# Transformer layer with convolution, gated linear attention and block-split feed-forward products

A Trainium2 kernel in Tile, and a series of changes to it. Each change is traced through the code, then its result is given.

The kernel normalises `x`, forms convolution and gated linear attention features, projects them with `w_out`, and runs a convolved feed-forward layer whose matrix products are built from sums of blocks. Most fp32 operands are split into a high and a low F32R part, and TensorE sums three products per pair in PSUM, where `psp` offers four slots of 4 KiB per partition. While `feature_chunk` multiplies, it pops closures from the list `between`, so the attention steps of a head are issued between matmuls. The last section sums block products into the eight `y` tiles and PSUM banks, scales each row by `rstd_of`, adds the residual and stores the rows. Waits between engines come from tracked reads and writes of tiles, and `keep` pins the code order of some instructions.

## The inputs

The reference program's inputs, by name, type and shape:

~~~text
x: float32 [1, 1024, 1024]
norm_mix_pre: float32 [1, 1024]
norm_mix_post: float32 [1, 1024]
norm_ffn_pre: float32 [1, 1024]
norm_ffn_post: float32 [1, 1024]
w_in: float32 [1, 1024, 3104]
conv_a: float32 [1, 3, 512]
gate_up_fwd: float32 [1, 16, 256]
gate_bias_fwd: float32 [1, 256]
gate_up_bwd: float32 [1, 16, 256]
gate_bias_bwd: float32 [1, 256]
gla_head_norm: float32 [1, 128]
w_out: float32 [1, 1024, 1024]
w_up: float32 [1, 1024, 5632]
conv_ffn: float32 [1, 3, 5632]
w_down: float32 [1, 2816, 1024]
~~~

## The kernel

This version passes the check below. Parts that the changes do not touch are left out, as marked.

~~~python
from contextlib import ExitStack
import concourse.bass as bass
import concourse.tile as tile
from concourse import mybir
from concourse.masks import make_identity
from concourse._compat import with_exitstack
F32 = mybir.dt.float32
F32R = mybir.dt.float32r
I32 = mybir.dt.int32
AF = mybir.ActivationFunctionType
ALU = mybir.AluOpType
PSUM = bass.MemoryType.PSUM
DRAM = bass.MemoryType.DRAM
P = 128
D = 1024
L = 1024
KT = D // P
NT = L // P
HALF = 512
HEADS = 4
DK = 64
DV = 128
CH = 64
NC = L // CH
RANK = 16
FF = 2816
NFC = FF // P
EPS = 1e-6
O_GB, O_GC, O_GV, O_Q, O_K, O_V, O_GO, O_LR = 0, 512, 1024, 1536, 1792, 2048, 2560, 3072
VR = 544
VH = VR // 2
NQ = NFC // 2
NG = -(-NFC // 4)
N_IDLE = 26
# ... lines 35 to 55 left out
):
# ... lines 57 to 63 left out
    edge = ctx.enter_context(tc.tile_pool(name="edge", bufs=1, side="right"))
    edge.tile([P, 56], F32, tag="fill", name="fill_r")
    cpool = ctx.enter_context(tc.tile_pool(name="cpool", bufs=1))
    actp = ctx.enter_context(tc.tile_pool(name="actp", bufs=4))
    ypool = ctx.enter_context(tc.tile_pool(name="ypool", bufs=8))
    wpool = ctx.enter_context(tc.tile_pool(name="wpool", bufs=6))
    rawp = ctx.enter_context(tc.tile_pool(name="rawp", bufs=3))
    psp = ctx.enter_context(tc.tile_pool(name="psp", bufs=4, space=PSUM))
    dramp = ctx.enter_context(tc.tile_pool(name="dramp", bufs=8, space=DRAM))
    def ps_tile(name):
        return psp.tile([P, 1024], F32, tag="ps", name=name)
    def act_tile(name):
        return actp.tile([P, KT, HALF], F32R, tag="act", name=name)
    wu_d = dramp.tile([P, 4, 4, HALF], F32, tag="wud", name="wud", bufs=1)
    wu_p = {c: dramp.tile([P, 4, 4, P], F32, tag="wup", name=f"wup{c}", bufs=2) for c in (4, 5)}
    wd_d = [dramp.tile([P, 4, HALF], F32, tag="wdd", name=f"wdd{q}", bufs=NQ) for q in range(NQ)]
    def row_tile(name):
        return ypool.tile([P, D], F32, tag="y", name=name)
    def up_begin(k, tile, after):
        t = [tile(f"wu{k}{x}").rearrange("p (a n) -> p a n", a=2) for x in "gv"]
        for c, w in zip((0, FF), t):
            if after is not None:
                nc.gpsimd.tensor_copy(w[:, 0, 0:1], after)
            load = nc.gpsimd.dma_start(out=w, in_=w_up[:, k::4, c : c + HALF])
        loads.append(load)
        return t
    def block_sums(ag, av):
        nc.gpsimd.tensor_add(av[:, 1], av[:, 0], av[:, 1])
        nc.gpsimd.tensor_sub(av[:, 0], ag[:, 0], av[:, 0])
        nc.gpsimd.tensor_sub(ag[:, 0], av[:, 1], ag[:, 0])
        nc.gpsimd.tensor_sub(ag[:, 1], ag[:, 1], ag[:, 0])
    def up_end(k, ag, av):
        block_sums(ag, av)
        nc.gpsimd.dma_start(out=wu_d[:, 1:3, k, :], in_=av)
        nc.gpsimd.dma_start(out=wu_d[:, 0:4:3, k, :], in_=ag)
    def pair_begin(c, tile, after):
        t = [tile(f"wp{c}{x}") for x in "gv"]
        for o, w in zip((c, NFC + c), t):
            if after is not None:
                nc.gpsimd.tensor_copy(w[:, 0:1], after)
            v = w.rearrange("p (k n) -> p k n", n=P)
            for ks in (slice(0, 4), slice(4, KT)):
                load = nc.gpsimd.dma_start(out=v[:, ks], in_=w_up[:, ks, o * P : (o + 1) * P])
        loads.append(load)
        return [w.rearrange("p (a n) -> p a n", a=2) for w in t]
    def pair_end(c, ag, av):
        block_sums(ag, av)
        nc.gpsimd.dma_start(out=wu_p[c][:, 1:3].rearrange("p a k n -> p a (k n)"), in_=av)
        nc.gpsimd.dma_start(out=wu_p[c][:, 0:4:3].rearrange("p a k n -> p a (k n)"), in_=ag)
    def down_begin(q, tile, after):
        w1, w2 = (tile(f"wd{2 * q + i}r") for i in range(2))
        for i, w in enumerate((w1, w2)):
            if after is not None:
                nc.gpsimd.tensor_copy(w[:, 0:1], after)
            load = nc.gpsimd.dma_start(out=w, in_=w_down[(2 * q + i) * P : (2 * q + i + 1) * P, :])
        loads.append(load)
        return w1, w2
    def down_end(q, w1, w2):
        lo, hi = slice(0, HALF), slice(HALF, D)
        nc.gpsimd.tensor_sub(w1[:, lo], w1[:, hi], w1[:, lo])
        nc.gpsimd.tensor_sub(w1[:, hi], w2[:, hi], w1[:, hi])
        nc.gpsimd.tensor_sub(w2[:, hi], w2[:, hi], w1[:, lo])
        nc.gpsimd.tensor_sub(w2[:, lo], w2[:, lo], w2[:, hi])
        for i, w in enumerate((w1, w2)):
            nc.gpsimd.dma_start(out=wd_d[q][:, 2 * i : 2 * i + 2, :].rearrange("p a t -> p (a t)"), in_=w)
    def border_tile(name):
        return wpool.tile([P, D], F32R, tag="w", name=name).bitcast(F32)
# ... lines 131 to 133 left out
    def side(tile=row_tile, after=None, ahead=0):
        if jobs:
            begin, end, i = jobs.pop(0)
            begun.append((end, i, begin(i, tile, after)))
        while len(begun) > ahead:
            end, i, t = begun.pop(0)
            with tc.issue_after(loads[-1].ins) if ahead else ExitStack():
                end(i, *t)
    NPB = 21
    eps = cpool.tile([P, 1], F32, tag="eps", name="eps")
    prm = cpool.tile([P, P + NPB], F32, tag="prm", name="prm")
    ident = cpool.tile([P, P], F32, tag="ident", name="ident")
    make_identity(nc, ident)
    nc.vector.memset(eps, EPS)
    small = ctx.enter_context(tc.tile_pool(name="small", bufs=4))
    small.tile([P, 32], F32, tag="fill", name="fill_l", bufs=1)
    pinned = [False]
    def keep(ins):
        return tc.keep_in_program_order(ins) if pinned[0] else ins
    def rstd_of(ss, width, rest=None):
        n = ss.shape[1]
        v = small.tile([P, n], F32, tag=f"rv{n}", name="rv")
        a = small.tile([P, n], F32, tag=f"rs{n}", name="rs")
        t = small.tile([P, n], F32, tag=f"rt{n}", name="rt")
        bias = eps[:, 0:1] if rest is None else rest
        keep(nc.scalar.activation(a, ss, AF.Ln, bias=bias, scale=1.0 / width))
        keep(nc.vector.tensor_scalar(v, ss, 1.0 / width, bias, op0=ALU.mult, op1=ALU.add))
        keep(nc.scalar.activation(a, a, AF.Exp, scale=-0.5))
        if n == 1:
            keep(nc.vector.scalar_tensor_tensor(t, a, v[:, 0:1], a, op0=ALU.mult, op1=ALU.mult))
        else:
            nc.vector.tensor_mul(t, a, a)
            nc.vector.tensor_mul(t, t, v)
        keep(nc.vector.tensor_scalar(t, t, -0.5, 1.5, op0=ALU.mult, op1=ALU.add))
        keep(nc.vector.tensor_mul(a, a, t))
        return a
    def gain_tile(pool, g, name, bufs):
        t = pool.tile([P, D], F32, tag=name, name=name, bufs=bufs)
        nc.sync.dma_start(out=t, in_=g[0:1, :].broadcast_to([P, D]))
        return t
    def split_weight(raw, shape, name, pool=None, tag="w"):
        pool = pool or wpool
        hi = pool.tile(shape, F32R, tag=tag, name=name + "h")
        lo = pool.tile(shape, F32R, tag=tag, name=name + "l")
        nc.scalar.copy(hi, raw)
        nc.vector.tensor_sub(lo, raw, hi.bitcast(F32))
        return hi, lo
    def load_cols(pieces, name):
        n = sum(w for _, _, w in pieces)
        raw = rawp.tile([P, KT, n], F32, tag="raw", name=name + "r")
        o = 0
        for src, c0, w in pieces:
            nc.sync.dma_start(out=raw[:, :, o : o + w], in_=src[:, :, c0 : c0 + w])
            o += w
        return split_weight(raw, [P, KT, n], name)
    def act_table(name):
        tc.keep_in_program_order(nc.scalar.preload_act_table_set(name))
    def feature_chunk_halves(w, act, name, apart=False):
        wh, wl = w
        ps = ps_tile(name)
        for hf in range(2):
# ... lines 195 to 198 left out
            for k in range(KT):
                keep(nc.tensor.matmul(o, wh[:, k, :], xh[:, k, :], start=(k == 0), stop=False))
                keep(nc.tensor.matmul(o, wh[:, k, :], xl[:, k, :], start=False, stop=False))
                keep(nc.tensor.matmul(o, wl[:, k, :], xh[:, k, :], start=False, stop=(k == KT - 1)))
                if k == KT // 2 - 1:
                    yield
            yield ps
    between = []
    def feature_chunk(w, act, name):
        wh, wl = w
        ps = ps_tile(name)
        o = [ps[:, hf * HALF : (hf + 1) * HALF] for hf in range(2)]
        for k in range(KT):
            for a, wt in ((0, wh), (1, wh), (0, wl)):
                for hf in range(2):
                    nc.tensor.matmul(o[hf], wt[:, k, :], act[hf][a][:, k, :], start=(k == 0 and wt is wh and a == 0),
                                     stop=(k == KT - 1 and wt is wl))
            if between:
                between.pop(0)()
        return ps
    def transpose_steps(h, act, t, name, parts=1):
        hi, lo = act[t // 4]
        sl = slice((t % 4) * P, (t % 4 + 1) * P)
        pieces = []
        for i in range(parts):
            ks = slice(i * KT // parts, (i + 1) * KT // parts)
            ps = ps_tile(f"{name}_{i}")[:, 0 : D // parts].rearrange("p (k t) -> p k t", t=P)
            for k in range(ks.start, ks.stop):
                keep(nc.tensor.transpose(ps[:, k - ks.start, :], h[:, k * P : (k + 1) * P], ident))
            pieces.append((ks, ps))
        yield
        for ks, ps in pieces:
            keep(nc.scalar.copy(hi[:, ks, sl], ps))
        yield
        for ks, ps in pieces:
            keep(nc.vector.tensor_sub(lo[:, ks, sl], ps, hi[:, ks, sl].bitcast(F32)))
    def transpose_split(h, act, t, name, parts=1):
        for _ in transpose_steps(h, act, t, name, parts):
            pass
    hT = [(act_tile(f"hTh{i}"), act_tile(f"hTl{i}")) for i in range(2)]
    mix = ExitStack()
    gp = mix.enter_context(tc.tile_pool(name="gp", bufs=1))
    V = [gp.tile([P, HEADS * DV], F32, tag=f"V{t}", name=f"V{t}") for t in range(NT)]
    lrT = gp.tile([96, L], F32R, tag="lrT", name="lrT")
    yT = [None] * KT
    def swish_gate(h):
        w = load_cols([(w_in, O_GO + h * P, P)], f"go{h}")
        ps = feature_chunk(w, hT, f"pgo{h}")
        yT[4 + h] = ypool.tile([P, L], F32, tag="y", name=f"yT{4 + h}")
        nc.scalar.activation(yT[4 + h], ps, AF.Silu)
    act_table("natural_log_exp_and_others")
    with ExitStack() as n1:
        np_ = n1.enter_context(tc.tile_pool(name="np", bufs=2))
        xts = [np_.tile([P, D], F32, tag="x", name=f"x{t}", bufs=4) for t in range(NT)]
        lr96 = np_.tile([P, NT, 96], F32R, tag="lr96", name="lr96", bufs=1)
        def load_x(t):
            nc.sync.dma_start(out=xts[t], in_=x[t * P : (t + 1) * P, :])
        def load_vr(i):
            pool = rawp if i < 3 else np_
            raw = pool.tile([P, 2, VR], F32, tag="raw", name=f"vr{i}r", bufs=3 if i < 3 else 1)
            nc.sync.dma_start(out=raw[:, :, 0:512], in_=w_in[:, 2 * i : 2 * i + 2, O_V : O_V + 512])
            nc.sync.dma_start(out=raw[:, :, 512:VR], in_=w_in[:, 2 * i : 2 * i + 2, O_LR : O_LR + 32])
            return raw
# ... lines 262 to 268 left out
        stk = np_.tile([P, 2, P], F32, tag="stk", name="stk", bufs=1)
# ... lines 270 to 277 left out
        def vr_tiles(i):
            pool = wpool if i < 3 else np_
            return [pool.tile([P, 2, VR], F32R, tag="w", name=f"vr{i}{c}") for c in "hl"]
        vrw = [vr_tiles(i) for i in range(4)]
        def split_hi(i):
            keep(nc.scalar.copy(vrw[i][0], vraw[i]))
        def split_lo(i):
            keep(nc.vector.tensor_sub(vrw[i][1], vraw[i], vrw[i][0].bitcast(F32)))
        def norm_stats(t):
            hs[t] = h = np_.tile([P, D], F32, tag="h", name=f"h{t}")
            ss = small.tile([P, 1], F32, tag="ss", name=f"ss{t}")
            keep(nc.scalar.activation(h, xts[t], AF.Square, accum_out=ss))
            return rstd_of(ss, D)
        def norm_scale(t, rs, parts=1):
            for i in range(parts):
                r = slice(i * D // parts, (i + 1) * D // parts)
                keep(nc.vector.scalar_tensor_tensor(hs[t][:, r], xts[t][:, r], rs[:, 0:1], g1[:, r],
                                                    op0=ALU.mult, op1=ALU.mult))
        def proj_v(t, order):
# ... lines 297 to 299 left out
            for j, (k, i) in enumerate(order):
                wh, wl = vrw[k // 2]
                a, w = ((th, wh), (tl, wh), (th, wl))[i]
                for n in range(2):
                    keep(nc.tensor.matmul(ps[:, n * 512 : n * 512 + VH], a[:, k, sl],
                                          w[:, k % 2, n * VH : (n + 1) * VH],
                                          start=(j == 0), stop=(j == 3 * KT - 1)))
                yield
            nc.scalar.copy(V[t][:, 0:VH], ps[:, 0:VH])
            nc.scalar.copy(V[t][:, VH:512], ps[:, 512 : 512 + 512 - VH])
            lr = ps[:, 512 + 512 - VH : 512 + VH]
            z = lr96[:, t, :]
# ... lines 312 to 314 left out
        def take(it, n):
            for _ in range(n):
                next(it, None)
        pinned[0] = True
        idle = ps_tile("idle")[:, 0:P]
        for _ in range(N_IDLE):
            keep(nc.tensor.transpose(idle, ident, ident))
        rs = norm_stats(0)
        norm_scale(0, rs, 2)
        split_hi(0)
        split_lo(0)
# ... lines 326 to 343 left out
        order = [(k, i) for i in (0, 2, 1) for k in range(KT)]
        for t in range(1, NT):
            pv = proj_v(t, order)
            if t == 1:
                take(pv, 12)
            if t + 2 < NT:
                norm_scale(t + 2, norm_stats(t + 2))
            if t + 1 < NT:
                transpose_split(hs[t + 1], hT, t + 1, f"tx{t + 1}")
            if t + 3 < NT:
                load_x(t + 3)
            take(pv, 25)
# ... lines 356 to 365 left out
        pt = ps_tile("plr")
        for t in range(NT):
            nc.tensor.transpose(pt[0:96, t * P : (t + 1) * P], lr96[:, t, :].bitcast(F32), ident)
        nc.vector.tensor_copy(lrT, pt[0:96, :])
    def ffn_tap(t, r):
        return prm[:, t * 44 + r : t * 44 + r + 1]
    def conv_tap(t, r):
        return prm[:, 132 + t * 4 + r : 132 + t * 4 + r + 1]
    g_head = prm[:, 144:145]
    def gate_bias(h):
        return prm[:, 145 + h : 146 + h]
    up_raw = gp.tile([32, HEADS, P], F32, tag="upraw", name="upraw")
    up96 = gp.tile([96, HEADS, P], F32R, tag="up96", name="up96")
# ... lines 379 to 385 left out
    mask = gp.tile([P, 2, CH], I32, tag="mask", name="mask")
    rst = gp.tile([P, NC, CH], F32, tag="rst", name="rst")
    rstv = rst.rearrange("p c i -> p (c i)")
    Am = gp.tile([P, 2, HALF], F32, tag="Am", name="Am")
    mtmp = Am.rearrange("p a i -> p (a i)")[:, 0 : 2 * CH].rearrange("p (a i) -> p a i", a=2)
    nc.gpsimd.memset(mtmp, 1.0)
    for hf in range(2):
        r = slice(hf * CH, (hf + 1) * CH)
        nc.gpsimd.affine_select(out=mtmp[r, 0, :], in_=mtmp[r, 0, :], pattern=[[1, CH]], base=0,
                                channel_multiplier=-1, compare_op=ALU.is_ge, fill=0.0)
        nc.gpsimd.affine_select(out=mtmp[r, 1, :], in_=mtmp[r, 1, :], pattern=[[-1, CH]], base=0,
                                channel_multiplier=1, compare_op=ALU.is_ge, fill=0.0)
    nc.vector.tensor_copy(mask, mtmp)
    nc.gpsimd.memset(rst, 1.0)
    nc.gpsimd.memset(rst[0:DK, :, 0:1], 0.0)
    nc.gpsimd.memset(rst[DK:P, :, CH - 1 : CH], 0.0)
    nc.gpsimd.memset(Am, 0.0)
    units = ExitStack()
    mp = units.enter_context(tc.tile_pool(name="mp", bufs=1, side="right"))
    def unit(tag, name, dt=F32, bufs=1):
        return mp.tile([P, L], dt, tag=tag, name=name, bufs=bufs)
    S = mp.tile([P, NC, DV], F32, tag="S", name="S")
    nc.vector.memset(S[0:DK, 0, :], 0.0)
    nc.vector.memset(S[DK:P, NC - 1, :], 0.0)
    last_act = [None]
    def gla_head(h):
        w = load_cols([(w_in, O_Q + h * DK, DK), (w_in, O_K + h * DK, DK)], f"qk{h}")
        ps = feature_chunk(w, hT, f"pqk{h}")
        qd = unit("qd", f"qd{h}", bufs=2)
        kd = unit("kd", f"kd{h}")
        nc.scalar.activation(qd[0:DK], ps[0:DK], AF.Copy, scale=DK ** -0.5)
        nc.scalar.activation(qd[DK:P], ps[0:DK], AF.Copy, scale=DK ** -0.5)
        nc.vector.tensor_copy(kd[0:DK], ps[DK:P])
        nc.scalar.copy(kd[DK:P], ps[DK:P])
        yield
        pg = ps_tile(f"pg{h}")
        for hf in range(2):
            nc.tensor.matmul(pg[:, hf * HALF : (hf + 1) * HALF], up96[:, h, :], lrT[:, hf * HALF : (hf + 1) * HALF],
                             start=True, stop=True)
        m = unit("m", f"m{h}")
        cum = unit("cum", f"cum{h}")
        nc.scalar.activation(cum, pg, AF.Abs, bias=gate_bias(h))
        nc.vector.tensor_scalar(m, pg, gate_bias(h), 0.0, op0=ALU.add, op1=ALU.min)
        nc.scalar.activation(cum, cum, AF.Exp, scale=-1.0)
        nc.scalar.activation(cum, cum, AF.Ln, bias=1.0)
        nc.vector.tensor_sub(m, m, cum)
        nc.vector.tensor_tensor_scan(cum[0:DK], rstv[0:DK], m[0:DK], 0.0, op0=ALU.mult, op1=ALU.add)
        nc.vector.tensor_tensor_scan(cum[DK:P, ::-1], rstv[DK:P, ::-1], m[DK:P, ::-1], 0.0, op0=ALU.mult, op1=ALU.add)
        cl = small.tile([P, NC], F32, tag="cl", name=f"cl{h}")
        dec = small.tile([P, NC], F32, tag="dec", name=f"dec{h}")
# ... lines 436 to 438 left out
        s = 1.0 / 16.0
        nc.scalar.activation(dec, cl, AF.Exp, scale=s)
        kin = unit("kin", f"kin{h}")
        nc.scalar.activation(m, cum, AF.Exp, scale=s)
        nc.scalar.activation(kin, cum, AF.Exp, scale=-s)
        nc.vector.tensor_sub(cumv, cl.unsqueeze(2).to_broadcast([P, NC, CH]), cumv)
        nc.scalar.activation(cum, cum, AF.Exp, scale=s)
        nc.vector.tensor_mul(qd, qd, m)
        nc.vector.tensor_mul(kin, kin, kd)
        nc.vector.tensor_mul(cum, cum, kd)
        yield
        A = gp.tile([P, HALF], F32, tag="A", name=f"A{h}")
        tiles = {}
        def decayed():
            pk = ps_tile(f"pko{h}")
            for t in range(NT):
                nc.tensor.transpose(pk[:, t * P : (t + 1) * P], cum[:, t * P : (t + 1) * P], ident)
            tiles["koT"] = unit("koT", f"koT{h}")
            nc.scalar.copy(tiles["koT"], pk)
        def scores(i):
            if i == 0:
                tiles["sc"] = ps_tile(f"sc{h}")
            sc = tiles["sc"]
            for c in range(4 * i, 4 * i + 4):
                r = slice((c % 2) * CH, (c % 2 + 1) * CH)
                tk = slice(c * CH, (c + 1) * CH)
                for d in range(2):
                    dr = slice(d * DK, (d + 1) * DK)
                    o0 = d * HALF + (c // 2) * CH
                    nc.tensor.matmul(sc[r, o0 : o0 + CH], kin[dr, tk], qd[dr, tk], start=True, stop=True)
            if i == 3:
                for d in range(2):
                    nc.vector.copy_predicated(
                        Am[:, d, :].rearrange("p (c i) -> p c i", i=CH),
                        mask[:, d : d + 1, :].to_broadcast([P, NC // 2, CH]),
                        sc[:, d * HALF : (d + 1) * HALF].rearrange("p (c i) -> p c i", i=CH))
                nc.vector.tensor_add(A, Am[:, 0, :], Am[:, 1, :])
        def states(i):
            b = i // 2
            if i % 2 == 0:
                tiles["kv"] = ps_tile(f"kv{h}_{b}")
            kv = tiles["kv"]
            for c8 in range(4 * (i % 2), 4 * (i % 2) + 4):
                t = b * 4 + c8 // 2
                par = c8 % 2
                r = slice(par * CH, (par + 1) * CH)
                o0 = par * HALF + (c8 // 2) * DV
                nc.tensor.matmul(kv[:, o0 : o0 + DV], tiles["koT"][r, t * P : (t + 1) * P], V[t][r, h * DV : (h + 1) * DV],
                                 start=True, stop=True)
            if i % 2 == 0:
                return
            kvv = kv.rearrange("p (a i d) -> p a i d", a=2, d=DV)
            for par in range(2):
                lo_c = b * 8 + par
                n = 4 if lo_c + 6 + 1 <= NC - 1 else 3
                nc.scalar.copy(S[0:DK, lo_c + 1 : lo_c + 1 + 2 * n - 1 : 2, :], kvv[0:DK, par, 0:n, :])
                i0 = 1 if lo_c == 0 else 0
                c0 = lo_c + 2 * i0
                n = 4 - i0
                last_act[0] = nc.scalar.copy(S[DK:P, c0 - 1 : c0 - 1 + 2 * n - 1 : 2, :], kvv[DK:P, par, i0:4, :])
            if b == 1:
                scan()
        def step_f(c):
            nc.vector.scalar_tensor_tensor(S[0:DK, c + 1, :], S[0:DK, c, :], dec[0:DK, c : c + 1], S[0:DK, c + 1, :],
                                           op0=ALU.mult, op1=ALU.add)
        def step_b(c):
            nc.vector.scalar_tensor_tensor(S[DK:P, c - 1, :], S[DK:P, c, :], dec[DK:P, c : c + 1], S[DK:P, c - 1, :],
                                           op0=ALU.mult, op1=ALU.add)
        def scan():
            for c in range(1, 8):
                step_f(c)
            for i in range(8, 15):
                step_b(NC + 6 - i)
                step_f(i)
            for c in range(7, 0, -1):
                step_b(c)
        between.insert(0, decayed)
        if h == 0:
            between.append(lambda: None)
        for group in (((states, 0), (states, 1)), ((states, 2), (states, 3)), [(scores, i) for i in range(4)]):
            between.append(lambda group=group: [step(i) for step, i in group])
        yield
        po = ps_tile(f"po{h}")
        for inner in (True, False):
            for c in range(NC) if inner else (c for g in range(0, NC, 4) for c in (g, g + 2, g + 1, g + 3)):
                t, par = divmod(c, 2)
                o0 = par * HALF + t // 2 * DV
                o = po[t % 2 * CH : (t % 2 + 1) * CH, o0 : o0 + DV]
                if inner:
                    r = slice(par * CH, (par + 1) * CH)
                    nc.tensor.matmul(o, A[r, t * CH : (t + 1) * CH], V[t][r, h * DV : (h + 1) * DV],
                                     start=t < 2, stop=False, skip_group_check=True)
                else:
                    nc.tensor.matmul(o, qd[:, c * CH : (c + 1) * CH], S[:, c, :], start=False, stop=True,
                                     skip_group_check=True)
        on = unit("sq", f"on{h}")
        ov = on.rearrange("p (t d) -> p t d", d=DV)
        ss = small.tile([P, NT], F32, tag="ssh", name=f"ssh{h}")
        with tc.high_priority() if h == 0 else ExitStack():
            nc.scalar.activation(on, po, AF.Square)
            nc.vector.reduce_sum(out=ss, in_=ov, axis=mybir.AxisListType.X)
            rs = rstd_of(ss, DV)
            nc.vector.tensor_mul(ov, po.rearrange("p (t d) -> p t d", d=DV), rs.unsqueeze(2).to_broadcast([P, NT, DV]))
        yield
        def outputs():
            pt = ps_tile(f"pot{h}")
            ptv = pt.rearrange("p (a b c i) -> p a b c i", b=2, c=2, i=CH)
            for s in range(NT):
                nc.tensor.transpose(ptv[:, s % 4, :, s // 4, :], on[:, s * P : (s + 1) * P], ident)
            nc.vector.scalar_tensor_tensor(yT[4 + h], pt, g_head, yT[4 + h], op0=ALU.mult, op1=ALU.mult)
        if h + 1 < HEADS:
            between.append(outputs)
        else:
            outputs()
    def conv_tile(j, last):
        w = load_cols([(w_in, O_GC + j * P, P)], f"gc{j}")
        ps = feature_chunk(w, hT, f"pgc{j}")
        c = unit("cc", f"c{j}")
        nc.scalar.copy(c, ps)
        yield
        w = load_cols([(w_in, O_GV + j * P, P)], f"gv{j}")
        ps = feature_chunk(w, hT, f"pgv{j}")
        nc.vector.tensor_mul(c, c, ps)
        u = unit("cu", f"u{j}")
        nc.scalar.activation(u, c, AF.Copy, scale=conv_tap(1, j))
        nc.vector.scalar_tensor_tensor(u[:, 1:L], c[:, 0 : L - 1], conv_tap(0, j), u[:, 1:L], op0=ALU.mult, op1=ALU.add)
        nc.vector.scalar_tensor_tensor(u[:, 0 : L - 1], c[:, 1:L], conv_tap(2, j), u[:, 0 : L - 1],
                                       op0=ALU.mult, op1=ALU.add)
        yield
        w = load_cols([(w_in, O_GB + j * P, P)], f"gb{j}")
        yT[j] = ypool.tile([P, L], F32, tag="y", name=f"yT{j}")
        if last:
            pinned[0] = True
            for i, ps in enumerate(feature_chunk_halves(w, hT, f"pgb{j}", True)):
                if i % 2:
                    r = slice(i // 2 * HALF, (i // 2 + 1) * HALF)
                    nc.vector.tensor_mul(yT[j][:, r], u[:, r], ps[:, r])
            pinned[0] = False
        else:
            nc.vector.tensor_mul(yT[j], u, feature_chunk(w, hT, f"pgb{j}"))
    def conv_steps():
        for j in range(4):
            yield from conv_tile(j, j == 3)
            yield
# ... lines 583 to 610 left out
    w2p = ffn.enter_context(tc.tile_pool(name="w2p", bufs=4))
    def act2_tile(name, shape=(P, KT, HALF)):
        return act2.tile(list(shape), F32R, tag="act2", name=name)
    def split(hi, lo, src):
        nc.scalar.copy(hi, src)
        nc.vector.tensor_sub(lo, src, hi.bitcast(F32))
    cvp = ffn.enter_context(tc.tile_pool(name="cvp", bufs=3))
    korder = [4, 5, 6, 7, 0, 1, 2, 3]
    def piece(tag, name):
        if tag in ("w", "r"):
            return (w2p if tag == "w" else cvp).tile([P, D], F32R, tag=tag, name=name)
        return unit(tag, name, F32R, 2 if tag == "qd" else 1)
    homes = [("qd", "kd"), ("m", "cum"), ("kin", "koT"), ("qd", "r"), ("r", "r"), ("S",), ("w", "sq"), ("cc", "cu")]
    wo = {}
    for k, home in zip(korder, homes):
        raw = rawp.tile([P, D], F32, tag="raw", name=f"wo{k}r")
        nc.sync.dma_start(out=raw, in_=w_out[k * P : (k + 1) * P, :])
        if len(home) == 1:
            both = mp.tile([P, 2, D], F32R, tag=home[0], name=f"wo{k}")
# ... lines 630 to 635 left out
    def split_y(hf):
        for k in korder:
            split(yS[hf][0][:, k, :], yS[hf][1][:, k, :], yT[k][:, hf * HALF : (hf + 1) * HALF])
    x2d = [dramp.tile([P, D], F32, tag="x2d", name=f"x2d{t}") for t in range(NT)]
    ep = ExitStack()
    op = ep.enter_context(tc.tile_pool(name="op", bufs=1))
    gpost = gain_tile(op, norm_mix_post, "gpost", 1)
    g2 = gain_tile(op, norm_ffn_pre, "g2", 1)
    hn = [None] * NT
    normed = [None] * NT
    def behind(t):
        stack = ExitStack()
        for ins in normed[t]:
            stack.enter_context(tc.issue_after(ins.ins))
        return stack
    def w_out_tile(t):
        x2 = row_tile(f"x2_{t}")
        nc.sync.dma_start(out=x2, in_=x[t * P : (t + 1) * P, :])
        ps = ps_tile(f"pw{t}")
        yh, yl = yS[t // 4]
        sl = slice((t % 4) * P, (t % 4 + 1) * P)
        for i, k in enumerate(korder):
            wh, wl = wo[k]
# ... lines 659 to 666 left out
        ss = small.tile([P, 1], F32, tag="ss", name=f"ssy{t}")
# ... lines 668 to 672 left out
        ss = small.tile([P, 1], F32, tag="ss", name=f"ssx{t}")
# ... lines 674 to 714 left out
    def w_tile(name, shape):
        n_w[0] += 1
        pool = wpool if n_w[0] % 10 < 6 else w2p
        return pool.tile(shape, F32R, tag="w", name=name)
    def product(o, a, b, start):
        (ah, al), (bh, bl) = a, b
        for k in range(4):
            for q, (w, m) in enumerate(((ah, bh), (ah, bl), (al, bh))):
                nc.tensor.matmul(o, w[:, k, :], m[:, k, :], start=start and k == 0 and q == 0, stop=k == 3 and q == 2,
                                 skip_group_check=True)
    def spare_tile(name):
        return w_tile(name, [P, D]).bitcast(F32)
    n_raw = [0]
    N_R = 2
    def raw_tile(shape, name, ring=2):
        n_raw[0] += 1
        if ring == 2 and n_raw[0] % 6 >= 3:
            return cvp.tile(shape, F32, tag="r", name=name)
        return rawp.tile(shape, F32, tag="raw", name=name)
    def load(shape, src, name, ring=2):
        raw = raw_tile(shape, name, ring)
        nc.sync.dma_start(out=raw, in_=src)
        return raw
    def load_gate(c, ring=2):
        return load([P, KT, P], w_up[:, :, c * P : (c + 1) * P], f"ug{c}r", ring)
    def split_gate(c, rg):
        h, l = (w_tile(f"ug{c}{x}", [P, KT, P]) for x in "hl")
        split(h, l, rg)
        return (h[:, 0:4], l[:, 0:4]), (h[:, 4:8], l[:, 4:8])
    def split_sums(c, z, name):
        h, l = (w_tile(f"us{c}{name}{x}", [P, 2, 4, P]) for x in "hl")
        split(h, l, z)
        return (h[:, 0], l[:, 0]), (h[:, 1], l[:, 1])
    def split_last(c, rv):
        w = w_tile(f"uv{c}", [P, 2, 4, P])
        split(w[:, 0], w[:, 1], rv)
        return w[:, 0], w[:, 1]
    pair = {}
    N_EARLY, N_DRAM = 4, 6
    def begin_sums(c, ring=2):
        t = pair.setdefault(c, {})
        g = wu_d[:, :, :, c * P : (c + 1) * P] if c < N_EARLY else wu_p[c]
        t["r23"], t["r14"] = (raw_tile([P, 2, 4, P], f"us{c}{i}r", ring) for i in range(2))
        for i, z in enumerate((t["r23"], t["r14"])):
            for a in range(2):
                nc.sync.dma_start(out=z[:, a], in_=g[:, 2 * i + a])
        r = (NFC + c) * P
        t["rv"] = load([P, 4, P], w_up[:, 4:8, r : r + P], f"uv{c}r", ring)
    def sum_tile(c, i, shape, name):
        if c % 2 == 0:
            pool, tag = ((sp, "r"), (sp, "r"), (cvp, "r"), (cvp, "r"))[i]
        else:
            pool, tag = ((rawp, "raw"), (rawp, "raw"), (rawp, "raw"), (cvp, "r"))[i]
        return pool.tile(shape, F32, tag=tag, name=name)
    def make_sums(c):
        t = pair.setdefault(c, {})
        t["rg"], rv = (sum_tile(c, i, [P, KT, P], f"u{x}{c}r") for i, x in enumerate("gv"))
        for w, o in ((t["rg"], c), (rv, NFC + c)):
            nc.sync.dma_start(out=w, in_=w_up[:, :, o * P : (o + 1) * P])
        t["r23"], t["r14"] = (sum_tile(c, 2 + i, [P, 2, 4, P], f"us{c}{i}r") for i in range(2))
        t["rv"] = rv[:, 4:8]
        s2, s3, s1, s4 = t["r23"][:, 0], t["r23"][:, 1], t["r14"][:, 0], t["r14"][:, 1]
        nc.gpsimd.tensor_add(s1, rv[:, 0:4], rv[:, 4:8])
        nc.gpsimd.tensor_sub(s2, s1, t["rg"][:, 0:4])
        nc.gpsimd.tensor_sub(s3, t["rg"][:, 0:4], rv[:, 0:4])
        nc.gpsimd.tensor_sub(s4, t["rg"][:, 4:8], s2)
    def begin(c, t=None):
        pair[c] = {}
        raw = load_gate(c, 0)
        with ExitStack() if t is None else behind(t):
            pair[c]["a11"], pair[c]["a12"] = split_gate(c, raw)
    def bank(name):
        return ps_tile(name)[:, 0:HALF]
    def first(c, pa=None, cv=None):
        s = pair[c]
        s["pa"] = bank(f"pa{c}") if pa is None else pa
        s["cv"] = row_tile(f"cv{c}") if cv is None else cv
        product(s["pa"], s["a11"], (b1[0][:, 0:4], b1[1][:, 0:4]), True)
    def first_out(c):
        nc.scalar.copy(pair[c]["cv"][:, 0:HALF], pair[c]["pa"])
    def second(c):
        s = pair[c]
        product(s["pa"], s["a12"], (b1[0][:, 4:8], b1[1][:, 4:8]), False)
    def early_cv(c):
        return cvp.tile([P, D], F32, tag="r", name=f"cv{c}")
# ... lines 800 to 811 left out
    act2 = ffn.enter_context(tc.tile_pool(name="act2", bufs=3, side="right"))
    sp = ffn.enter_context(tc.tile_pool(name="sp", bufs=N_R))
    h2_transpose(5)
    early = [ps_tile(f"pa{i}") for i in range(2)]
    def early_bank(c):
        return early[c // 2][:, c % 2 * HALF : (c % 2 + 1) * HALF]
# ... lines 818 to 832 left out
    T = {}
    def block_tile(n, name):
        T[n] = act_tile(name) if n in (1, 2) else act2_tile(name)
        v = T[n].rearrange("p (a k) t -> p a k t", a=2)
        T[n] = (v[:, 0], v[:, 1])
        return T[n]
    def split_block(n, src):
        h, l = block_tile(n, f"t{n}")
        for i in range(4):
            sl = slice(i * P, (i + 1) * P)
            split(h[:, :, sl], l[:, :, sl], src(i))
    def last_block(i):
        return b22[i // 2][:, i % 2]
    def sum_1(i):
        t1, t2 = sums[i][:, 0:4], sums[i][:, 4:8]
        nc.vector.tensor_sub(t1, last_block(i), t2)
        return t1
    def sum_4(i):
        sl = slice(i * P, (i + 1) * P)
        t4 = sums[i][:, 4:8]
        nc.vector.tensor_sub(t4, b1[0][:, 4:8, sl].bitcast(F32), t4)
        nc.vector.tensor_add(t4, t4, b1[1][:, 4:8, sl].bitcast(F32))
        return t4
# ... lines 856 to 861 left out
    act_d = [dramp.tile([P, 7, HALF], F32, tag="actd", name=f"actd{q}", bufs=NQ) for q in range(NQ)]
    odd = {}
    def dwconv(r, src, name):
        u = row_tile(name)
        nc.scalar.activation(u, src, AF.Copy, scale=ffn_tap(1, r))
        nc.vector.scalar_tensor_tensor(u[:, 1:L], src[:, 0 : L - 1], ffn_tap(0, r), u[:, 1:L], op0=ALU.mult, op1=ALU.add)
        nc.vector.scalar_tensor_tensor(u[:, 0 : L - 1], src[:, 1:L], ffn_tap(2, r), u[:, 0 : L - 1],
                                       op0=ALU.mult, op1=ALU.add)
        return u
    def up(c, before=iter(())):
# ... lines 872 to 876 left out
        if N_EARLY <= c + 2 < N_DRAM:
            g = (sp, cvp)[c % 2].tile([P, KT, P], F32, tag="r", name=f"ug{c + 2}r")
# ... lines 879 to 932 left out
    def gate_and_store(c, cg, cv):
        lo, hi = slice(0, HALF), slice(HALF, L)
        uv = dwconv(NFC + c, cv, f"uv{c}")
        yield
# ... lines 937 to 943 left out
        if c % 2 == 0:
            odd[q] = ug
            store(out=act_d[q][:, 0, :], in_=ug[:, lo])
            return
        a1, a2 = odd[q], ug
# ... lines 949 to 951 left out
        nc.vector.tensor_add(z12[:, 0], a1[:, hi], a2[:, hi])
        nc.vector.tensor_sub(z34[:, 0], a1[:, lo], a1[:, hi])
        yield
        nc.vector.tensor_sub(z12[:, 1], z12[:, 0], a1[:, lo])
        nc.vector.tensor_sub(z34[:, 1], a2[:, lo], z12[:, 1])
        store(out=act_d[q][:, 3:5, :], in_=z12)
        store(out=act_d[q][:, 5:7, :], in_=z34)
# ... lines 959 to 964 left out
    gpost2 = rawp.tile([P, D], F32, tag="raw", name="gpost2")
# ... lines 966 to 968 left out
    def operands(m, q):
        raw = raw_tile([P, 2, HALF], f"d{m}_{q}r")
        w = which[m]
        here = m < 3 and q == NQ - 1
        if not here:
            nc.sync.dma_start(out=raw[:, 0, :], in_=act_d[q][:, w[0], :])
        if w[1] is None:
# ... lines 976 to 994 left out
    open_tile = [None]
    def passes(o, h, l, t, start, stop, r=slice(0, HALF)):
        sl = slice(t * P, (t + 1) * P)
        for i, (a, b) in enumerate(((h, h), (h, l), (l, h))):
            nc.tensor.matmul(o, a[:, 0, sl], b[:, 1, r], start=start and i == 0, stop=stop and i == 2,
                             skip_group_check=True)
    def big_product(m, banks, start):
        for q in range(NQ):
            h, l = operands(m, q)
            for t in range(4):
                passes(banks[t], h, l, t, start and q == 0, q == NQ - 1)
    def four_banks(name):
        tiles = [ps_tile(f"{name}{i}") for i in range(2)]
        return [tiles[t % 2][:, t // 2 * HALF : (t // 2 + 1) * HALF] for t in range(4)]
    lo, hi = slice(0, HALF), slice(HALF, D)
    y = [row_tile(f"y{t}") for t in range(NT)]
    def evict(rows, half, bank, add=None):
        for t in range(4):
            o = y[rows + t][:, half]
            if add is None:
                nc.scalar.copy(o, bank[t])
            else:
                done = nc.vector.tensor_add(o, y[add[0] + t][:, add[1]], bank[t])
        return done if add else None
    pa = four_banks("pda")
    big_product(2, pa, True)
    evict(0, lo, pa)
    pb = four_banks("pdb")
    big_product(1, pb, True)
    evict(0, lo, pb, (0, lo))
    pc = four_banks("pdc")
    big_product(3, pc, True)
    evict(0, hi, pc)
    big_product(6, pb, False)
    evict(0, hi, pb, (0, hi))
    pd = four_banks("pdd")
    big_product(5, pd, True)
    evict(4, hi, pd)
    evict(0, hi, pd, (0, hi))
    big_product(7, pb, False)
    done_v = evict(4, hi, pb, (4, hi))
    nc.scalar.copy(y[4][:, lo], pb[0])
    done_a = nc.scalar.copy(y[NT - 1][:, 256:HALF], pb[3][:, 256:HALF])
    ops4 = [operands(4, q) for q in range(NQ)]
    def out_tile(t):
        x2 = raw_tile([P, D], f"x2r{t}")
        (nc.gpsimd if t < 4 else nc.sync).dma_start(out=x2, in_=x2d[t])
        o = w_tile(f"o{t}", [P, D]).bitcast(F32)
        yg = w_tile(f"yg{t}", [P, D]).bitcast(F32)
        ss = small.tile([P, 3], F32, tag="ssf", name=f"ssf{t}")
        return x2, o, yg, ss
    def finish(t, x2, yg, o, rs):
        if t == NT - 2:
            nc.scalar.activation(o, yg, AF.Copy, scale=rs[:, 0:1])
            nc.gpsimd.tensor_add(o, o, x2)
            nc.gpsimd.dma_start(out=out[t * P : (t + 1) * P, :], in_=o)
            return
        for r in (lo, hi) if t == NT - 1 else (slice(0, D),):
            nc.vector.scalar_tensor_tensor(o[:, r], yg[:, r], rs[:, 0:1], x2[:, r], op0=ALU.mult, op1=ALU.add)
            (nc.gpsimd if t < 4 else nc.sync).dma_start(out=out[t * P : (t + 1) * P, r], in_=o[:, r])
    for t in range(4):
        x2, o, yg, ss = out_tile(t)
        with tc.issue_after(done_a.ins), tc.issue_after(done_v.ins):
            nc.scalar.activation(o, y[t], AF.Square, accum_out=ss[:, 0:1])
            nc.vector.tensor_mul(yg, y[t], gpost2)
            finish(t, x2, yg, o, rstd_of(ss[:, 0:1], D))
    for t in range(4):
        r4 = 4 + t
        x2, o, yg, ss = out_tile(r4)
        with tc.issue_after(done_a.ins):
            nc.scalar.activation(o[:, hi], y[r4][:, hi], AF.Square, accum_out=ss[:, 0:1])
        nc.vector.tensor_mul(yg[:, hi], y[r4][:, hi], gpost2[:, hi])
        rest = eps[:, 0:1]
        edges = (0, 256, HALF) if t == 3 else (0, HALF)
        n_p = len(edges) - 1
        for i, (e0, e1) in enumerate(zip(edges, edges[1:])):
            r = slice(e0, e1)
            bank, fresh = pb[t], t == 0 or i == 1
            if fresh:
                bank = ps_tile(f"pdl{t}")
            for q in range(NQ):
                passes(bank[:, r], *ops4[q], t, fresh and q == 0, q == NQ - 1, r)
            src = bank[:, r]
            if fresh:
                src = y[r4][:, r]
                nc.vector.tensor_add(src, src, bank[:, r])
            nc.scalar.activation(o[:, r], src, AF.Square, accum_out=ss[:, i + 1 : i + 2])
            s1 = ss[:, i : i + 1]
            nc.vector.tensor_scalar(s1, s1, 1.0 / D, rest, op0=ALU.mult, op1=ALU.add)
            rest = s1
            nc.vector.tensor_mul(yg[:, r], src, gpost2[:, r])
        finish(r4, x2, yg, o, rstd_of(ss[:, n_p : n_p + 1], D, rest))
    ffn.close()
_INS = ['x', 'norm_mix_pre', 'norm_mix_post', 'norm_ffn_pre', 'norm_ffn_post', 'w_in', 'conv_a',
        'gate_up_fwd', 'gate_bias_fwd', 'gate_up_bwd', 'gate_bias_bwd', 'gla_head_norm',
        'w_out', 'w_up', 'conv_ffn', 'w_down']
_OUTS = [((1, 1024, 1024), 'float32')]
def kernel(**inputs):
# ... lines 1093 to 1099 left out
    for name in _INS:
        a = _np.ascontiguousarray(inputs[name])
        arrays[f"in_{name}_dram"] = a
        args.append(nc.dram_tensor(f"in_{name}_dram", a.shape, _mybir.dt.from_np(a.dtype), kind="ExternalInput").ap())
    for i, (shape, dtype) in enumerate(_OUTS):
        dt = _mybir.dt.from_np(_np.dtype(dtype))
        args.append(nc.dram_tensor(f"out_{i}_dram", shape, dt, kind="ExternalOutput").ap())
# ... lines 1107 to 1112 left out
~~~

## The check

Each version is built for the chip and then run in the instruction-level simulator with its race detector on. The run must end, and the outputs must be finite and agree with the reference within bounds. A version can fail by a data race (a PSUM bank conflict among them), a semaphore race, a deadlock, NaN or inf, wrong values, a read of memory that it has not written, or a refusal by the build. The simulator fills memory that was never written with NaN and refuses most reads of bytes that still belong to an earlier tile. Tile gives a tile its slot at its first write; tiles of one tag take their slots in the order in which the code first writes them, while other ready work may be reordered; a deadlock over slots is found when the kernel is built.

## Change 1, to the kernel above

~~~diff
--- before.py
+++ after.py
@@ -156,9 +156,8 @@
         a = small.tile([P, n], F32, tag=f"rs{n}", name="rs")
         t = small.tile([P, n], F32, tag=f"rt{n}", name="rt")
         bias = eps[:, 0:1] if rest is None else rest
-        keep(nc.scalar.activation(a, ss, AF.Ln, bias=bias, scale=1.0 / width))
+        keep(nc.scalar.activation(a, ss, AF.Abs_reciprocal_sqrt, bias=bias, scale=1.0 / width))
         keep(nc.vector.tensor_scalar(v, ss, 1.0 / width, bias, op0=ALU.mult, op1=ALU.add))
-        keep(nc.scalar.activation(a, a, AF.Exp, scale=-0.5))
         if n == 1:
             keep(nc.vector.scalar_tensor_tensor(t, a, v[:, 0:1], a, op0=ALU.mult, op1=ALU.mult))
         else:
~~~

`rstd_of` now computes its starting estimate `a` with a single `AF.Abs_reciprocal_sqrt` activation in place of the `AF.Ln` and `AF.Exp` pair. Two things are to be checked: whether every `rstd_of` call runs its activation with a table set that holds `Abs_reciprocal_sqrt`, given the `act_table` preloads, and whether the one correction step with `v` brings `a` within the bounds.

`act_table("natural_log_exp_and_others")` requests one set early, while the activation that runs in `rstd_of` is now `AF.Abs_reciprocal_sqrt`. The Trainium skill's page "ScalarE: Activation LUTs" states that a pass of the compiler back end puts a table load before every activation that needs one. A call reached with another set active therefore gets its own load, and a preload of a different set costs time and no values. `keep` fixes the place of the activation, not its table.

The activation and the `tensor_scalar` into `v` take the same `ss`, `1.0 / width` and `bias`. `ss` is a sum of squares, and `bias` is `eps` or a `rest` that grows from `eps`, so the argument is positive. With `a` equal to (1 + e)/sqrt(v), the factor 1.5 - 0.5·a·a·v turns it into (1 - 1.5e² - 0.5e³)/sqrt(v). Even e = 2^-7 leaves about 9e-5, and e = 2^-12 leaves about 9e-8, which is fp32 rounding. `a` is first written by the activation, so no line reads it empty.

Verdict: it passes the check.

Result: the version passed the check.

## Change 2, to the kernel above

~~~diff
--- before.py
+++ after.py
@@ -408,6 +408,7 @@
     nc.vector.memset(S[0:DK, 0, :], 0.0)
     nc.vector.memset(S[DK:P, NC - 1, :], 0.0)
     last_act = [None]
+    left = []
     def gla_head(h):
         w = load_cols([(w_in, O_Q + h * DK, DK), (w_in, O_K + h * DK, DK)], f"qk{h}")
         ps = feature_chunk(w, hT, f"pqk{h}")
@@ -512,11 +513,13 @@
                 step_f(i)
             for c in range(7, 0, -1):
                 step_b(c)
-        between.insert(0, decayed)
-        if h == 0:
-            between.append(lambda: None)
-        for group in (((states, 0), (states, 1)), ((states, 2), (states, 3)), [(scores, i) for i in range(4)]):
-            between.append(lambda group=group: [step(i) for step, i in group])
+        def all_states():
+            for step in left:
+                step()
+            left.clear()
+            for i in range(4):
+                states(i)
+        between.extend((decayed, lambda: None, all_states, lambda: None, lambda: [scores(i) for i in range(4)]))
         yield
         po = ps_tile(f"po{h}")
         for inner in (True, False):
@@ -1049,7 +1052,13 @@
             nc.gpsimd.tensor_add(o, o, x2)
             nc.gpsimd.dma_start(out=out[t * P : (t + 1) * P, :], in_=o)
             return
-        for r in (lo, hi) if t == NT - 1 else (slice(0, D),):
+        whole = t < NT - 1
+        if not whole:
+            r = slice(768, D)
+            nc.scalar.activation(o[:, r], yg[:, r], AF.Copy, scale=rs[:, 0:1])
+            nc.gpsimd.tensor_add(o[:, r], o[:, r], x2[:, r])
+            nc.scalar.dma_start(out=out[t * P : (t + 1) * P, r], in_=o[:, r])
+        for r in (slice(0, D),) if whole else (lo, slice(HALF, 768)):
             nc.vector.scalar_tensor_tensor(o[:, r], yg[:, r], rs[:, 0:1], x2[:, r], op0=ALU.mult, op1=ALU.add)
             (nc.gpsimd if t < 4 else nc.sync).dma_start(out=out[t * P : (t + 1) * P, r], in_=o[:, r])
     for t in range(4):
@@ -1069,7 +1078,7 @@
         n_p = len(edges) - 1
         for i, (e0, e1) in enumerate(zip(edges, edges[1:])):
             r = slice(e0, e1)
-            bank, fresh = pb[t], t == 0 or i == 1
+            bank, fresh = pb[t], t == 0 or i + 1 < n_p
             if fresh:
                 bank = ps_tile(f"pdl{t}")
             for q in range(NQ):
~~~

The change regroups the `between` steps of `gla_head` around `all_states`, finishes the last tile's columns from 768 on ScalarE and GpSimd, and makes that tile's first column piece the `fresh` one. Two things are to be checked: whether the `y[r4][:, r]` that the `fresh` branch adds has been written, and whether `decayed`, `all_states`, `scores` and `outputs` all run before their results are read.

In the last loop `t == 3` gives `edges` = (0, 256, HALF) and `n_p` = 2. At `i` = 0 the test `i + 1 < n_p` holds, so this piece is `fresh`: it takes a new bank, sets `src = y[r4][:, r]` with `r4` = 7 and columns 0 to 255, and adds the bank to it. The writes to this tile are `evict(4, hi, pd)` and `evict(4, hi, pb, (4, hi))`, which cover columns 512 to 1023, and `done_a`, which copies columns 256 to 511. Columns 0 to 255 receive nothing. The tile shares the eight slots of tag `y` with earlier row tiles, so `tensor_add(src, src, bank[:, r])` reads bytes left by an earlier tile. The partial sum meant for those columns still lies in `pb[3]`, so a chip would compute wrong values as well.

The five queued steps run `decayed`, then `all_states`, then `scores`. With one earlier `outputs` in front they are six, and a `feature_chunk` makes `KT` = 8 pops. The fault is the unwritten quarter row.

Verdict: it reads memory that it has not written, or goes out of bounds.

Result: the version read memory that it had not written, or went out of bounds.

~~~text
RuntimeError: Attempt to read data for sbuf tensor y7_6896 (id: 739) accessed memory that's potentially conflicting with
  - uu20_6820 (line 81, id: 726)
~~~

## Change 3, to the kernel above

~~~diff
--- before.py
+++ after.py
@@ -1049,7 +1049,13 @@
             nc.gpsimd.tensor_add(o, o, x2)
             nc.gpsimd.dma_start(out=out[t * P : (t + 1) * P, :], in_=o)
             return
-        for r in (lo, hi) if t == NT - 1 else (slice(0, D),):
+        whole = t < NT - 1
+        if not whole:
+            r = slice(768, D)
+            nc.scalar.activation(o[:, r], yg[:, r], AF.Copy, scale=rs[:, 0:1])
+            nc.gpsimd.tensor_add(o[:, r], o[:, r], x2[:, r])
+            nc.scalar.dma_start(out=out[t * P : (t + 1) * P, r], in_=o[:, r])
+        for r in (slice(0, D),) if whole else (lo, slice(HALF, 768)):
             nc.vector.scalar_tensor_tensor(o[:, r], yg[:, r], rs[:, 0:1], x2[:, r], op0=ALU.mult, op1=ALU.add)
             (nc.gpsimd if t < 4 else nc.sync).dma_start(out=out[t * P : (t + 1) * P, r], in_=o[:, r])
     for t in range(4):
~~~

In `finish`, the last tile's columns from 768 on are now scaled on ScalarE, added on GpSimd and stored from the scalar queue, while VectorE handles the rest. Two things are to be checked: whether the three column ranges of `o` cover the row exactly once, and whether the new store is ordered after the `tensor_add` into `o[:, r]` and its inputs `yg` and `x2`.

For `t == NT - 1` the new branch handles `slice(768, D)`, 256 columns, and the loop that follows handles `lo`, 512 columns, and `slice(HALF, 768)`, 256 columns. They meet at 512 and 768 and add up to 1024, and each range is stored to its own columns of `out`. For the other tiles `whole` is true and the loop keeps `slice(0, D)`, while tile `NT - 2` returns earlier.

On the last 256 columns ScalarE writes `o[:, r]`, GpSimd reads and rewrites it with `x2`, and the scalar queue's DMA reads it. These are a read after a write twice over on the same tile, and the tracked accesses put a wait for completion on each, so the store starts after the sum has landed. `yg[:, hi]` comes from the `tensor_mul` with `gpost2`, `x2` from the load in `out_tile`, and `rs` from the last instruction of `rstd_of`; each is a tracked input. `o`, `yg` and `x2` lie in SBUF, which GpSimd may access. The earlier `Square` into `o[:, hi]` is a tracked write ahead of the `Copy`.

Verdict: it passes the check.

Result: the version passed the check.

## Change 4, to the kernel above

~~~diff
--- before.py
+++ after.py
@@ -408,6 +408,7 @@
     nc.vector.memset(S[0:DK, 0, :], 0.0)
     nc.vector.memset(S[DK:P, NC - 1, :], 0.0)
     last_act = [None]
+    left = []
     def gla_head(h):
         w = load_cols([(w_in, O_Q + h * DK, DK), (w_in, O_K + h * DK, DK)], f"qk{h}")
         ps = feature_chunk(w, hT, f"pqk{h}")
@@ -512,11 +513,13 @@
                 step_f(i)
             for c in range(7, 0, -1):
                 step_b(c)
-        between.insert(0, decayed)
-        if h == 0:
-            between.append(lambda: None)
-        for group in (((states, 0), (states, 1)), ((states, 2), (states, 3)), [(scores, i) for i in range(4)]):
-            between.append(lambda group=group: [step(i) for step, i in group])
+        def all_states():
+            for step in left:
+                step()
+            left.clear()
+            for i in range(4):
+                states(i)
+        between.extend((decayed, lambda: None, all_states, lambda: None, lambda: [scores(i) for i in range(4)]))
         yield
         po = ps_tile(f"po{h}")
         for inner in (True, False):
~~~

`gla_head` now appends its steps to the end of `between`, with all four `states` calls in one `all_states` step that first empties the new list `left`. Two things are to be checked: whether `outputs` of the previous head and the five steps are all popped before `po` needs them, and whether the `ps` slots suffice with both `kv` tiles written in one step.

`feature_chunk` runs `between.pop(0)()` once per round over `KT` = 8, so one call takes eight entries. The `extend` queues five, and one `outputs` of the previous head may stand in front, which makes six. The kernel above, given as passing, must itself clear four or five entries between this `yield` and `po`, and the one printed pop from `between` is in `feature_chunk`, so such a call runs in that gap, and its eight pops cover six. The order is right: `outputs`, then `decayed` writing `koT`, then `all_states` reading it and ending in `scan`, then `scores` writing `A`. `po` reads `A` and `S` after that. `left` is empty, so its loop does nothing.

`psp` has four slots. The chunk's own `ps` holds one throughout the call. In code order `pt` is read into `yT` before `pk` is written, `pk` is copied to `koT` before the first `kv`, and `states(1)` copies that `kv` into `S` before `states(2)` writes the second, which `states(3)` empties before `sc`. At most two tiles are live at once, and no reader of one tile waits for a later tile, so no circle over slots can form.

Verdict: it passes the check.

Result: the version passed the check.

## Change 5, on top of change 3

~~~diff
--- before.py
+++ after.py
@@ -408,6 +408,7 @@
     nc.vector.memset(S[0:DK, 0, :], 0.0)
     nc.vector.memset(S[DK:P, NC - 1, :], 0.0)
     last_act = [None]
+    left = []
     def gla_head(h):
         w = load_cols([(w_in, O_Q + h * DK, DK), (w_in, O_K + h * DK, DK)], f"qk{h}")
         ps = feature_chunk(w, hT, f"pqk{h}")
@@ -547,7 +548,7 @@
                 nc.tensor.transpose(ptv[:, s % 4, :, s // 4, :], on[:, s * P : (s + 1) * P], ident)
             nc.vector.scalar_tensor_tensor(yT[4 + h], pt, g_head, yT[4 + h], op0=ALU.mult, op1=ALU.mult)
         if h + 1 < HEADS:
-            between.append(outputs)
+            left.append(outputs)
         else:
             outputs()
     def conv_tile(j, last):
~~~

The change adds a list `left` beside `last_act`, and every head but the last now appends its `outputs` closure to it instead of to `between`. Two things are to be checked: whether each `outputs` closure is called before `split_y` reads `yT[4 + h]`, and whether the remaining `between` steps keep `decayed` ahead of the `states` calls that read `koT`.

For `h` = 0, 1 and 2 the test `h + 1 < HEADS` holds, and `left.append(outputs)` stores the closure. The name `left` is new in this diff, whose two uses of it are the binding and the append, while `feature_chunk` pops from `between`, a different list. Three closures are therefore never called; head 3 alone calls `outputs()` directly. `outputs` holds the transposes of `on` into `pt` and the `scalar_tensor_tensor` that multiplies `pt` and `g_head` into `yT[4 + h]`. Without it `yT[4]`, `yT[5]` and `yT[6]` keep what `swish_gate` wrote, the `AF.Silu` gate alone. `split_y` walks `korder`, which contains 4, 5 and 6, and splits these tiles as operands for `w_out`. So 3 of 8 blocks, 384 of 1024 rows of the contraction, lack the attention result.

`between.insert(0, decayed)` still puts `decayed` first, and the groups with `states` are appended behind it, so `koT` is written before it is read. All memory read has been written and nothing waits for the missing steps, so the kernel ends with finite but wrong outputs.

Verdict: it gives wrong values.

Result: the version gave wrong values.

~~~text
output 0 (1, 1024, 1024): relative error 5.149e-01 (under 2e-2 is asked for); farthest at (0, 686, 93): 3.6153078079223633 for -1.1074821949005127
~~~

## Change 6, on top of change 3

~~~diff
--- before.py
+++ after.py
@@ -156,9 +156,8 @@
         a = small.tile([P, n], F32, tag=f"rs{n}", name="rs")
         t = small.tile([P, n], F32, tag=f"rt{n}", name="rt")
         bias = eps[:, 0:1] if rest is None else rest
-        keep(nc.scalar.activation(a, ss, AF.Ln, bias=bias, scale=1.0 / width))
+        keep(nc.scalar.activation(a, ss, AF.Abs_reciprocal_sqrt, bias=bias, scale=1.0 / width))
         keep(nc.vector.tensor_scalar(v, ss, 1.0 / width, bias, op0=ALU.mult, op1=ALU.add))
-        keep(nc.scalar.activation(a, a, AF.Exp, scale=-0.5))
         if n == 1:
             keep(nc.vector.scalar_tensor_tensor(t, a, v[:, 0:1], a, op0=ALU.mult, op1=ALU.mult))
         else:
~~~

`rstd_of` replaces its `AF.Ln` and `AF.Exp` activations with one `AF.Abs_reciprocal_sqrt`, leaving the correction that uses `v` as it stands. Two things are to be checked: whether the result `a` stays within the reference's bounds after that single correction, for every `width` and `bias` passed, and whether the table set active at each call, pinned ones included, provides `Abs_reciprocal_sqrt`.

The printed calls pass `width` = `D` or `DV`, with `bias` = `eps` or, for the last four tiles, `rest`. That `rest` is `eps` plus the mean-square parts already summed, so the argument of the root is always positive. `v` is formed from the same `ss`, scale and `bias`. For `n == 1` one instruction forms a·v·a, and for the eight columns of `ssh` two `tensor_mul` form the same product. A start with relative error e then ends at 1.5e² + 0.5e³: one percent becomes 1.5e-4, and 0.1 percent becomes 1.5e-6. No `width` or `bias` enters that formula, so one correction serves every call.

`AF.Abs_reciprocal_sqrt` needs a set that holds it. The Trainium skill's page "ScalarE: Activation LUTs" warns that a missing entry gives a smooth wrong result, and says that the compiler back end guards against this with a load before each activation that needs one. `keep` orders the activation and does not remove its load. `finish` reads `rs` on ScalarE and VectorE after the final `tensor_mul(a, a, t)`, a tracked write, so both get the corrected value.

Verdict: it passes the check.

Result: the version passed the check.
